# A change to a kernel

A Trainium2 kernel in raw Bass. Each change is traced through the code before it is run; then its result is given, and at the end why.

## The inputs

From the reference program:

~~~python
D_MODEL = 1024
BATCH = 1
SEQ = 256
DEPTH = 2
DEC_BATCH = 1
DEC_SEQ = 256
PAST_LEN = 128
GRID_W = 64
Q_BLOCK = 128
HEAD_DIM = 64
EPS = 1e-6
A_HEADS = 8
A_KV_HEADS = 2
A_GROUP = A_HEADS // A_KV_HEADS
A_WIDTH = A_HEADS * HEAD_DIM
A_KV_WIDTH = A_KV_HEADS * HEAD_DIM
ROT_FREQS = HEAD_DIM // 4
ROPE_THETA = 10000.0
B_HEADS = 4
B_V_DIM = 2 * HEAD_DIM
B_QK_WIDTH = B_HEADS * 2 * HEAD_DIM
B_WIDTH = B_HEADS * B_V_DIM
N_BRANCHES = 2
IN_COLS = A_WIDTH + 2 * A_KV_WIDTH + 2 * B_QK_WIDTH + B_WIDTH + N_BRANCHES * D_MODEL
REL_BUCKETS = 32
REL_MAX_DIST = 128
N_EXPERTS = 16
N_GROUPS = 4
EXPERTS_PER_GROUP = N_EXPERTS // N_GROUPS
TOP_K = 2
D_FF_EXPERT = 512
kernel_name = 'hybrid_gqa_diffattn_grouped_moe_encoder'
_drawn_inputs = setup_inputs
def setup_inputs(seed: int = 0) -> dict:
    key = jax.random.key(seed)
    ks = jax.random.split(key, 32)
    f32 = jnp.float32
    def nrm(k, shape, scale):
        return jax.random.normal(k, shape, f32) * scale
    return {
        'x_prompt': nrm(ks[0], (BATCH, SEQ, D_MODEL), 1.0),
        'x_sample': nrm(ks[1], (DEC_BATCH, DEC_SEQ, D_MODEL), 1.0),
        'c_prompt': nrm(ks[2], (BATCH, D_MODEL), 1.0),
        'c_sample': nrm(ks[3], (DEC_BATCH, D_MODEL), 1.0),
        'w_ada': nrm(ks[4], (DEPTH, D_MODEL, 6 * D_MODEL), 0.5 * D_MODEL ** -0.5),
        'b_ada': nrm(ks[5], (DEPTH, 6 * D_MODEL), 0.02),
        'norm_attn': 1.0 + nrm(ks[6], (DEPTH, D_MODEL), 0.02),
        'norm_ffn': 1.0 + nrm(ks[7], (DEPTH, D_MODEL), 0.02),
        'w_in': nrm(ks[8], (DEPTH, D_MODEL, IN_COLS), D_MODEL ** -0.5),
        'q_norm_a': 1.0 + nrm(ks[9], (DEPTH, HEAD_DIM), 0.02),
        'k_norm_a': 1.0 + nrm(ks[10], (DEPTH, HEAD_DIM), 0.02),
        'lambda_q1': nrm(ks[11], (DEPTH, HEAD_DIM), 0.1),
        'lambda_k1': nrm(ks[12], (DEPTH, HEAD_DIM), 0.1),
        'lambda_q2': nrm(ks[13], (DEPTH, HEAD_DIM), 0.1),
        'lambda_k2': nrm(ks[14], (DEPTH, HEAD_DIM), 0.1),
        'subln_b': 1.0 + nrm(ks[15], (DEPTH, B_V_DIM), 0.02),
        'rel_bias': nrm(ks[16], (REL_BUCKETS, B_HEADS), 0.5),
        'w_branch_a': nrm(ks[17], (DEPTH, A_WIDTH, D_MODEL), A_WIDTH ** -0.5),
        'w_branch_b': nrm(ks[18], (DEPTH, B_WIDTH, D_MODEL), B_WIDTH ** -0.5),
        'w_out': nrm(ks[19], (DEPTH, D_MODEL, D_MODEL), D_MODEL ** -0.5),
        'w_router': nrm(ks[20], (D_MODEL, N_EXPERTS), D_MODEL ** -0.5),
        'router_bias': nrm(ks[21], (N_EXPERTS,), 0.01),
        'w_gate': nrm(ks[22], (DEPTH, N_EXPERTS, D_MODEL, D_FF_EXPERT), D_MODEL ** -0.5),
        'w_up': nrm(ks[23], (DEPTH, N_EXPERTS, D_MODEL, D_FF_EXPERT), D_MODEL ** -0.5),
        'w_down': nrm(ks[24], (DEPTH, N_EXPERTS, D_FF_EXPERT, D_MODEL), D_FF_EXPERT ** -0.5),
        'final_norm': 1.0 + nrm(ks[25], (D_MODEL,), 0.02),
    }
def setup_inputs(seed=0):
    import zlib
    import numpy as np
    out = dict(_drawn_inputs(seed))
    spreads = {}
    factors = {'norm_attn': 3.598,
     'q_norm_a': 8.0,
     'k_norm_a': 5.418,
     'lambda_q1': 3.363,
     'lambda_k1': 3.605,
     'lambda_q2': 3.302,
     'lambda_k2': 3.561,
     'subln_b': 3.761,
     'final_norm': 2.797}
    for name, (base, spread) in spreads.items():
        noise = np.random.default_rng([zlib.crc32(name.encode()), seed]).standard_normal(out[name].shape)
        drawn = base * np.exp(spread * noise) if base else spread * noise
        out[name] = __import__('jax').numpy.asarray(drawn.astype(out[name].dtype))
    for name, factor in factors.items():
        out[name] = (out[name] * factor).astype(out[name].dtype)
    return out
~~~

## The kernel

This version passes the check below. Parts that the changes do not touch are left out, as marked.

~~~python
import math
from contextlib import ExitStack
import numpy as np
import concourse.bass as bass
from concourse import mybir
F32 = mybir.dt.float32
F32R = mybir.dt.float32r
I32 = mybir.dt.int32
ALU = mybir.AluOpType
ACT = mybir.ActivationFunctionType
AX = mybir.AxisListType.X
P = 128
D = 1024
KC = D // P
SEQ = 256
GROUPS = 2
TOK = SEQ * GROUPS
TT = TOK // P
# ... lines 19 to 26 left out
NE = 16
# ... lines 28 to 33 left out
MC = MODS * KC
# ... lines 35 to 51 left out
ADA_FIRST = 2 * KC // 4
ADA_ROUND = 4
# ... lines 54 to 169 left out
    for half in range(2):
# ... lines 171 to 204 left out
        bank = ring[k % len(ring)]
# ... lines 206 to 216 left out
def layer_uses(layer):
# ... lines 218 to 244 left out
    steps = list(merge_steps())
    for what, i in merge_order():
        gate, y, j = steps[i]
        if what == "turn_b":
# ... lines 249 to 260 stand in the diff
    yield "ranks", (1,)
    yield "map", (7,)
X_BANKS = ((6, 7), (2, 3), (0, 1), (4, 5))
def final_uses():
    for g in range(GROUPS):
        for half in range(2):
            yield ("gate_row", g, half), (0, 1, 4, 5)
# ... lines 268 to 274 stand in the diff
    layer_count = layer_uses_of[DEPTH - 1][1]
    final_use, _ = psum_uses(final_uses())
    final_use = {k: (b, n + layer_count[b]) for k, (b, n) in final_use.items()}
    ctx = ExitStack()
    with ctx:
        def sb(name, shape, dt=F32):
            return ctx.enter_context(nc.sbuf_tensor(name, shape, dt))
        def sem(name):
            return ctx.enter_context(nc.semaphore(name))
        h2_dram = nc.dram_tensor("rows_by_token", (TOK, D), F32, kind="Internal").ap()
        y_dram = nc.dram_tensor("y_by_choice", (2 * TOK, D), F32, kind="Internal").ap()
        rel_dram = nc.dram_tensor("bias_by_distance", (P, B_HEADS, 512), F32, kind="Internal").ap()
        with ExitStack() as under:
            ring = [under.enter_context(nc.sbuf_tensor(f"ring{s}", [P, 4096], F32)) for s in range(RING)]
            hT = under.enter_context(nc.sbuf_tensor("hT", [P, KC, TOK], F32))
        w_lo = [sb(f"w_lo{s}", [P, 4096], F32R) for s in range(4)]
        w_hi = sb("w_hi", [P, W_BUFS, KC, P], F32R)
        x_hi = sb("x_hi", [P, KC, TOK], F32R)
        x_lo = sb("x_lo", [P, KC, TOK], F32R)
        xT = sb("xT", [P, KC, TOK])
        bias = sb("bias", [P, B_HEADS, 2, SEQ])
# ... lines 296 to 302 left out
        def part(at, n):
            return z[:, at:at + n]
# ... lines 305 to 339 left out
        x_diag = part(11264, TOK).rearrange("p (t n) -> p t n", t=TT)
        x_rms = part(11776, 2 * TT).rearrange("p (i t) -> p i t", i=2)
        gate_rows = ring[1][:, 0:GROUPS * D].rearrange("p (g d) -> p g d", g=GROUPS)
        norm_row = ring[1][:, GROUPS * D:(GROUPS + 1) * D]
        gate_diag = ring[2][:, 0:GROUPS * D].rearrange("p (g c n) -> p g c n", g=GROUPS, c=KC)
        x_squares = ring[2][:, GROUPS * D:(GROUPS + 1) * D]
        with ExitStack() as under:
            tmp = under.enter_context(nc.sbuf_tensor("tmp", [P, 2, TOK], F32))
        br_hi = sb("br_hi", [P, 2, 4, P], F32R)
        root = sb("root", [P, 2, TOK])
        squares = root[:, :, SEQ:TOK]
        silu = tmp
        act_rows = root[:, 0, :]
        rstd = sb("rstd", [P, TOK])
        ka_turned = rstd
        params = sb("params", [P, DEPTH, PAR_W])
        cur = sb("cur", [P, PAR_W])
        cg = part(10248, GROUPS * KC).rearrange("p (g k) -> p g k", g=GROUPS)
        cs = sb("cs", [P, KC, 32 + GROUPS * (ADA_ROUND - 1)])
        cs_at = GROUPS * (ADA_ROUND - 1)
        mod = sb("mod", [P, MC, GROUPS])
# ... lines 361 to 366 stand in the diff
        nmax = sb("nmax", [P, 3, 2, 2])
        psums = sb("psums", [P, 3, 2, 2])
# ... lines 369 to 372 left out
        sc = part(10240, 64).rearrange("p (t e) -> p t e", t=TT)
        biased = part(10304, 64).rearrange("p (t e) -> p t e", t=TT)
# ... lines 375 to 381 stand in the diff
        beats = part(11392, 512).rearrange("p (i q a b) -> p i q a b", i=2, a=EPG, b=EPG)
        picked = part(11904, (TT + 1) * NE)
        rank = part(11984, (TT + 1) * NE)
# ... lines 385 to 390 stand in the diff
        reached = part(9216, 200).rearrange("p (m i) -> p m i", m=2 * TT)
        in_tile = part(9416, 192).rearrange("p (m i) -> p m i", m=2 * TT)
# ... lines 393 to 406 left out
        bank = [ctx.enter_context(nc.psum_tensor(f"bank{b}", [P, 512], F32)) for b in range(8)]
        def K(name, rows=P):
            at, n = CONST_COLS[name]
            return const[0:rows, at:at + n]
# ... lines 411 to 417 stand in the diff
            names += [f"nmax_{slot}", f"exp_{slot}", f"prob_{slot}", f"pT_{slot}"]
        S = {n: sem(n) for n in names}
        full = [sem(f"full{b}") for b in range(8)]
        free = [sem(f"free{b}") for b in range(8)]
        layer_sems = list(S.values()) + full + free
# ... lines 423 to 453 left out
        in_pool = sem("in_pool")
# ... lines 455 to 478 left out
        class Own:
            def __init__(self, eng, handle):
                self.eng, self.handle, self.n = eng, handle, 0
            def step(self, ins):
                ins.then_inc(self.handle, 1)
                self.n += 1
            def last(self):
                self.eng.wait_ge(self.handle, self.n)
            def upto(self, n):
                self.eng.wait_ge(self.handle, n)
        def wait_full(eng, use, key):
            b, n = use[key]
            eng.wait_ge(full[b], n + 1)
            return bank[b]
        def freed(ins, use, key):
            ins.then_inc(free[use[key][0]], 1)
        def pairs_of(eng):
            eng.wait_ge(S["plan_ready"], 1)
            before = eng.value_load(plan_i[0:1, 0:1], min_val=0, max_val=(DEPTH - 1) * MAX_TILES // 2)
            rest = eng.value_load(plan_i[0:1, 2:3], min_val=NE // 2 - 1, max_val=MAX_TILES // 2 - 1)
            return before, rest
        def pairs_until(eng, layer):
            eng.wait_ge(planned, layer + 1)
            return eng.value_load(plan_i[0:1, 1:2], min_val=0, max_val=(DEPTH - 1) * MAX_TILES // 2)
        def wait_landed(eng, layer, b):
# ... lines 504 to 506 left out
            eng.wait_ge(landed[s], layer * (16 * all_parts) + 16 * parts)
        def group_view(slot, b, c):
            n = W_IN[b][1] if b in W_IN else 512
            return slot[:, 0:KC * n].rearrange("p (k n) -> p k n", k=KC)[:, :, c * P:(c + 1) * P]
        def wait_h(eng, c):
# ... lines 512 to 518 stand in the diff
                dst = ring[SLOT[b]][:, :]
                if b.startswith("ada"):
                    src = t_in["w_ada"][layer:layer + 1, :, int(b[3:]) * 512:(int(b[3:]) + 1) * 512]\
# ... lines 522 to 609 left out
        def _(pe):
            mm = nc.tensor.matmul
            def take(use, key):
                b, n = use[key]
                if n:
                    pe.wait_ge(free[b], n)
                return bank[b]
            def done(use, key, ins):
                ins.then_inc(full[use[key][0]], 1)
            def keep_warm(out, n):
                for _ in range(n):
                    mm(out[:, 0:2 * P], K("ident"), const[:, 0:2 * P], start=True, stop=True)
# ... lines 622 to 660 left out
            def ada_rows(layer, i):
# ... lines 662 to 666 left out
                first, last = (i - nth, i - nth + ADA_ROUND - 1) if i >= ADA_FIRST else (i, i)
# ... lines 668 to 747 left out
            for layer in range(DEPTH):
# ... lines 749 to 882 left out
                for what, n in merge_order():
                    gate, y, j = steps[n]
                    if what == "turn_b":
                        ps = take(layer_use, ("turn_b", n))
                        pe.wait_ge(S["ob_ready"], n + 1)
                        for t in range(TT):
                            ins = nc.tensor.transpose(ps[:, t * P:(t + 1) * P], qbT[:, n, t * P:(t + 1) * P], K("ident"))
                        done(layer_use, ("turn_b", n), ins)
                        continue
                    if what == "gate":
# ... lines 893 to 896 left out
                        continue
                    if j == 0:
                        pe.wait_ge(S["o_lo_ready"], 4 if gate == "ga" else 8)
                    ps = take(layer_use, (y, j))
                    pe.wait_ge(S["br_lo_ready"], n + 1)
                    for k in range(4):
                        ins = mm3(ps[:, :], br_hi[:, n % 2, k, :], br_low[gate][:, k, j * P:(j + 1) * P],
                                  o_hi[gate][k], o_lo[gate][k], k == 0, k == 3)
# ... lines 905 to 942 stand in the diff
                            ins = nc.tensor.transpose(ps[:, q * P:(q + 1) * P], hT[:, 4 * half + q, t * P:(t + 1) * P],
                                                      K("ident"))
                        done(layer_use, ("rows", t, half), ins)
                def row_map():
                    ps = take(layer_use, "map")
                    pe.wait_ge(S["map_ready"], 1)
                    for m in range(2 * TT):
                        ins = mm(ps[:, 0:MAX_TILES], at_place[:, m, :], in_tile[:, m, :], start=(m == 0),
                                 stop=(m == 2 * TT - 1))
                    done(layer_use, "map", ins)
                ps = take(layer_use, "ranks")
                pe.wait_ge(S["pick_ready"], 1)
                width = (TT + 1) * NE
                mm(ps[:, 0:width], K("tri"), picked, start=True, stop=False)
                for k in range(1, TT + 1):
                    ins = mm(ps[:, k * NE:width], K("ones"), picked[:, 0:width - k * NE], start=False, stop=(k == TT))
                done(layer_use, "ranks", ins)
                pe.wait_ge(free[layer_use["mean2"][0]], layer_use["mean2"][1] + 1)
                keep_warm(bank[layer_use["mean2"][0]], 3)
# ... lines 962 to 1013 left out
                def expert(p, par, last=False):
                    n = (before + p) * 2 + par
                    ends_here = last and par == 1
                    first = 2 + 6 * par
# ... lines 1018 to 1072 left out
        def _(act):
            af = nc.scalar.activation
# ... lines 1075 to 1097 left out
            for t in range(TT):
                act.wait_ge(in_x[t], 16)
                af(x_square, got[0][:, t, :], ACT.Square, accum_out=x_rms[:, 0, t:t + 1]).then_inc(x_mean, 1)
# ... lines 1101 to 1103 left out
            af(cs[:, :, cs_at:cs_at + GROUPS].rearrange("p k g -> p g k"), cg[:, :, :], ACT.Silu).then_inc(silu_done, 1)
            af(x_rms[:, 1, :], x_rms[:, 0, :], ACT.Sqrt, bias=eps[:, 0:1], scale=1.0 / D).then_inc(x_mean, 1)
            def x_factors():
                act.wait_ge(x_rstd, 1)
                act.wait_ge(in_const, 16)
                for t in range(TT):
                    af(x_diag[:, t, :], K("ident"), ACT.Identity, scale=x_rms[:, 0, t:t + 1]).then_inc(x_diag_ready, 1)
                act.wait_ge(set_dve, 1)
                af(lam_s[0:1, 1, :, :], lam_s[0:1, 0, :, :], ACT.Exp).then_inc(set_act, 1)
# ... lines 1113 to 1120 left out
            def group_square(g, c):
# ... lines 1122 to 1124 left out
                af(hT[:, c, tok], xT[:, c, tok], ACT.Square).then_inc(S["sq_ready"], 1)
# ... lines 1126 to 1129 left out
            def norm_square(use, what, c, out):
                b, n = use[(what, c)]
                act.wait_ge(free[b], n + 1)
                af(out[:, c, :], xT[:, c, :], ACT.Square).then_inc(S["sq_ready"], 1)
            def high_part(layer, n):
# ... lines 1135 to 1140 left out
                nc.scalar.copy(w_hi[:, n % W_BUFS, :, :], group_view(ring[SLOT[b]], b, c)).then_inc(S["w_hi_ready"], 1)
            def weigh_first(layer, t):
                act.wait_ge(got_rows[t], layer * 16)
                af(got[0][:, t, :], got[0][:, t, :], ACT.Identity, scale=gw[:, 0, t:t + 1])\
                    .then_inc(S["got_weighed"], 1)
            def norm_split(layer):
                for what in SPLIT_ORDER:
                    c = int(what[1:])
                    if what[0] == "w":
                        if layer == 0:
                            high_part(layer, c)
                        continue
                    act.wait_ge(S["xn_ready"], c + 1)
                    for g in range(GROUPS):
                        tok = slice(g * SEQ, (g + 1) * SEQ)
                        h = hT[:, c, tok]
                        if c in SCALE_DVE:
                            ins = af(x_hi[:, c, tok], h, ACT.Identity, bias=mod[:, c, g:g + 1])
                        else:
                            ins = af(h, h, ACT.Identity, bias=mod[:, c, g:g + 1], scale=mul1[:, 0, c, g:g + 1])
                    if c not in SCALE_DVE:
                        ins.then_inc(S["h_ready_a"], 1)
# ... lines 1163 to 1170 stand in the diff
                        ins = af(h, h, ACT.Identity, bias=mod[:, 3 * KC + c, g:g + 1], scale=mul1[:, 1, c, g:g + 1])
                    ins.then_inc(S["h_ready_a"], 1)
            def ada_copy(i):
# ... lines 1174 to 1177 left out
                nc.scalar.copy(tmp[:, nth % 2, :], ps[:, :]).then_inc(S["ada_rows"], 1)
                act.wait_ge(S["ada_rows"], nth + 1)
                nc.scalar.sem_inc(free[layer_use[("ada_rows", i)][0]], 1)
            for layer in range(DEPTH):
# ... lines 1182 to 1187 left out
                if layer == 0:
                    for c in range(1, KC, 2):
                        ps = wait_full(act, use, ("back", c))
                        freed(nc.scalar.copy(xT[:, c, :], ps[:, :]), use, ("back", c))
# ... lines 1192 to 1227 left out
                for q in QKV_ORDER:
# ... lines 1229 to 1232 left out
                    elif q[:2] == "qa" or q == "ka":
# ... lines 1234 to 1237 left out
                        af(head_squares[:, r, :], ps[:, :], ACT.Square).then_inc(S["act_own"], 1)
                        roped += 1
                        af(dst, ps[:, :], ACT.Identity, scale=gamma).then_inc(S["act_own"], 1)
# ... lines 1241 to 1244 left out
                    elif q[:2] in ("qb", "kb"):
# ... lines 1246 to 1249 left out
                        nc.scalar.copy(dst, ps[:, :]).then_inc(S["act_own"], 1)
# ... lines 1251 to 1257 left out
                def branch_high(n):
# ... lines 1259 to 1265 left out
                    nc.scalar.copy(br_hi[:, n % 2, :, :], w[:, :, j * P:(j + 1) * P]).then_inc(S["br_hi_ready"], 1)
# ... lines 1267 to 1282 left out
                def turned_copy(k, slot):
                    name = "pT_" + ("a0", "a1", "b")[slot]
                    ps = wait_full(act, use, ("turn", k, slot))
                    nc.scalar.copy(pT[slot].rearrange("p k q -> p (k q)"), ps[:, :]).then_inc(S[name], 1)
# ... lines 1287 to 1322 left out
                for c in range(4):
                    nc.scalar.copy(o_hi["ga"][c], qaT[:, c, :]).then_inc(S["o_hi_ready"], 1)
                for n, (gate, y, j) in enumerate(steps):
# ... lines 1326 to 1329 left out
                    af(gates[:, n % 2, :], ps[:, :], ACT.Sigmoid).then_inc(S["gate_ready"], 1)
                    if 1 <= n <= 4:
                        turned = wait_full(act, use, ("turn_b", n - 1))
                        af(o_hi["gb"][n - 1], turned[:, :], ACT.Identity, scale=cur[:, PAR["subln"]:PAR["subln"] + 1])\
                            .then_inc(S["o_hi_ready"], 1)
# ... lines 1335 to 1340 left out
                for c in range(KC):
# ... lines 1342 to 1344 left out
                    nc.scalar.copy(x_hi[:, c, :], mT[:, c, :]).then_inc(S["x_hi_ready"], 1)
# ... lines 1346 to 1350 left out
                freed(af(tok_root2, ps[:, 0:TT], ACT.Sqrt, bias=eps[:, 0:1], scale=1.0 / D), use, "mean2")
                act.wait_ge(free[use["mean2"][0]], use["mean2"][1] + 1)
                nc.scalar.sem_inc(S["root_ready"], 1)
                af(warm[:, 0:1], eps[:, 0:1], ACT.Sigmoid)
                earlier = pairs_until(act, layer)
                act.wait_ge(w_landed[0][0], earlier * 16 + 16)
# ... lines 1357 to 1372 stand in the diff
                        nc.scalar.copy(rows_tok[:, t, half * 512:(half + 1) * 512], ps[:, :])\
# ... lines 1374 to 1380 stand in the diff
                        .then_inc(part_hi_ready, 1)
                before = earlier
                def high(k, p, par, h, buf, at):
# ... lines 1384 to 1386 left out
                    nc.scalar.copy(part_hi[buf], ring[EXPERT_SLOTS[par][k]][:, h * 2048:(h + 1) * 2048])\
                        .then_inc(part_hi_ready, 1)
                def rows_high(n, par):
                    act.wait_ge(xgT_done, n + 1)
                    for half in range(2):
                        ins = nc.scalar.copy(xg_hi[:, par, 4 * half:4 * half + 4, :].rearrange("p c n -> p (c n)"),
                                             bank[4 + half][:, :])
                    ins.then_inc(xg_hi_ready, 1)
                def places(p, par):
                    first = 2 + 6 * par
                    return (before + p) * 2 + par, (before + p) * 12 + first, [(first + 2 + i) % 4 for i in range(9)]
                def expert_begin(p, par, last=False):
# ... lines 1399 to 1403 left out
                    af(silu[:, par, :], bank[0][:, :], ACT.Silu).then_inc(silu_ready, 1)
# ... lines 1405 to 1409 left out
                def expert_end(p, par, last=False):
# ... lines 1411 to 1413 left out
                    nc.scalar.copy(aT_hi.rearrange("p f n -> p (f n)"), bank[6][:, :]).then_inc(aT_hi_ready, 1)
# ... lines 1415 to 1475 left out
        def _(dve):
# ... lines 1477 to 1486 left out
            def bias_table():
                dve.wait_ge(in_rel, 16 * 2)
                v.tensor_copy(relb_wide[0:BUCKETS, :, :],
                              relb[0:BUCKETS, :].unsqueeze(2).to_broadcast([BUCKETS, B_HEADS, P])).then_inc(set_bias, 1)
            def lam_products():
# ... lines 1492 to 1495 left out
                v.tensor_reduce(lam_s[0:1, 0, :, :], lam_pr[0:1, :, :, :], AX, ALU.add).then_inc(set_dve, 1)
# ... lines 1497 to 1526 left out
            def add_square(own, before, c):
# ... lines 1528 to 1530 left out
                first = mT[:, 0, :] if c == 1 else tmp[:, 0, :]
# ... lines 1532 to 1543 left out
            def norm_scale(c):
                if c not in SCALE_DVE:
                    v.tensor_tensor(hT[:, c, :], xT[:, c, :], rstd[:, :], ALU.mult).then_inc(S["xn_ready"], 1)
                    return
                for g in range(GROUPS):
                    tok = slice(g * SEQ, (g + 1) * SEQ)
                    ins = v.scalar_tensor_tensor(hT[:, c, tok], xT[:, c, tok], mul1[:, 0, c, g:g + 1], rstd[:, tok],
                                                 ALU.mult, ALU.mult)
                ins.then_inc(S["xn_ready"], 1)
            def norm_low(c):
                dve.wait_ge(S["x_hi_ready"], c + 1)
                if c not in SCALE_DVE:
                    v.tensor_tensor(x_lo[:, c, :], hT[:, c, :], x_hi[:, c, :].bitcast(F32), ALU.subtract)\
                        .then_inc(S["x_lo_ready"], 1)
                    return
                for g in range(GROUPS):
                    tok = slice(g * SEQ, (g + 1) * SEQ)
                    ins = v.scalar_tensor_tensor(x_lo[:, c, tok], hT[:, c, tok], mod[:, c, g:g + 1],
# ... lines 1562 to 1579 stand in the diff
                for n in range(ADA_ROUND if i >= ADA_FIRST else 1):
                    own.step(v.tensor_reduce(mod[:, 4 * (i + n):4 * (i + n) + 4, :],
                                             parts[:, :, n * GROUPS:(n + 1) * GROUPS, :], AX, ALU.add))
                own.last()
                v.sem_inc(free[layer_use[("ada_cols", i)][0]], 1)
            def ada_finish(own, which, m0, m1):
                bada = cur[:, PAR["b_ada"] + m0:PAR["b_ada"] + m1]
                own.step(v.tensor_tensor(mod[:, m0:m1, :], mod[:, m0:m1, :],
                                         bada.unsqueeze(2).to_broadcast([P, m1 - m0, GROUPS]), ALU.add))
# ... lines 1589 to 1591 left out
                own.step(v.scalar_tensor_tensor(mul1[:, which, :, :], mod[:, sc_:sc_ + KC, :], 1.0,
                                                cur[:, at:at + KC].unsqueeze(2).to_broadcast([P, KC, GROUPS]),
                                                ALU.add, ALU.mult))
                own.last()
                v.sem_inc(S["mod_ready"], 1)
            def group_rstd(own, g):
                b, n = layer_use[("sumsq", g)]
                dve.wait_ge(free[b], n + 1)
                tok = slice(g * SEQ, (g + 1) * SEQ)
# ... lines 1601 to 1608 left out
            def mix(t):
                dve.wait_ge(S["got_weighed"], t + 1)
                v.scalar_tensor_tensor(got[0][:, t, :], got[1][:, t, :], gw[:, 1, t:t + 1], got[0][:, t, :],
                                       ALU.mult, ALU.add).then_inc(S["mix_ready"], 1)
# ... lines 1613 to 1634 left out
            for layer in range(DEPTH):
# ... lines 1636 to 1686 left out
                for q in QKV_ORDER:
                    if q.startswith("rope"):
# ... lines 1689 to 1702 left out
                        v.tensor_tensor(x, tmp[:, 0, :], rstd[:, :], ALU.mult).then_inc(S["rope_done"], 1)
# ... lines 1704 to 1776 left out
                def pair_values_out(k):
                    c, g = PAIRS[k]
                    ps = wait_full(dve, use, ("pair_values", k))
                    v.tensor_copy(qaT[:, c, g * SEQ:(g + 1) * SEQ], ps[:, 0:SEQ]).then_inc(S["oa_ready"], 1)
# ... lines 1781 to 1803 left out
                def out_low(n):
                    dve.wait_ge(S["o_hi_ready"], n + 1)
                    if n < 4:
                        v.tensor_tensor(o_lo["ga"][n], qaT[:, n, :], o_hi["ga"][n].bitcast(F32), ALU.subtract)\
                            .then_inc(S["o_lo_ready"], 1)
                        return
                    b, uses = use[("turn_b", n - 4)]
                    v.scalar_tensor_tensor(o_lo["gb"][n - 4], bank[b][:, :], cur[:, PAR["subln"]:PAR["subln"] + 1],
                                           o_hi["gb"][n - 4].bitcast(F32), ALU.mult, ALU.subtract)\
                        .then_inc(S["o_lo_ready"], 1)
                    dve.wait_ge(S["o_lo_ready"], n + 1)
                    v.sem_inc(free[b], 1)
                def rows_scale(c):
                    rows = qbT[:, c, :].rearrange("p (g t d) -> p g t d", g=GROUPS, t=2)
                    factor = ob_rms[:, 0, :].rearrange("p (g c t) -> p c g t", g=GROUPS, c=B_HEADS)[:, c, :, :]
                    v.tensor_tensor(rows, rows, factor.unsqueeze(3).to_broadcast([P, GROUPS, 2, P]), ALU.mult)\
# ... lines 1820 to 1822 left out
                dve.wait_ge(S["ob_root"], 1)
                own.step(v.reciprocal(ob_rms[:, 0, :], ob_rms[:, 1, :]))
# ... lines 1825 to 1830 stand in the diff
                        .then_inc(S["x_lo_ready"], 1)
                for n, (gate, y, j) in enumerate(steps):
# ... lines 1833 to 1846 left out
                    if y == "yb":
# ... lines 1848 to 1850 left out
                        v.tensor_tensor(mT[:, j, :], mT[:, j, :], root[:, j % 2, :], ALU.add)\
                            .then_inc(S["m_ready"], 1)
                for c in range(4, KC):
                    merged_low(c)
                for j in range(KC):
# ... lines 1856 to 1861 stand in the diff
                dve.wait_ge(S["root_ready"], 1)
                own.step(v.reciprocal(tok_rstd2, tok_root2))
# ... lines 1864 to 1871 stand in the diff
                first_gate = EXPERT_SLOTS[0][0]
                def first_gate_low(h):
                    dve.wait_ge(part_hi_ready, earlier * 12 + h + 1)
# ... lines 1875 to 1881 stand in the diff
                own.step(v.tensor_tensor(biased[:, :, :], sc[:, :, :], rb[:, :].unsqueeze(1).to_broadcast([P, TT, NE]),
                                         ALU.add))
# ... lines 1884 to 1887 left out
                other, this = quad.unsqueeze(2).to_broadcast(pair), quad.unsqueeze(3).to_broadcast(pair)
                lower = K("lower").rearrange("p (a b) -> p a b", a=EPG)
# ... lines 1890 to 1932 left out
                own.step(v.tensor_tensor(over[0], over[0], over[1], ALU.add))
                own.last()
                own.step(v.tensor_reduce(sm[9], over[0].rearrange("p t a b -> p (t a) b"), AX, ALU.add))
                own.last()
                best_group = sm[9].unsqueeze(2).to_broadcast([P, TT * NG, EPG])
# ... lines 1938 to 1949 left out
                own.last()
                ps = wait_full(dve, use, "ranks")
                own.step(v.tensor_scalar(rank, ps[:, 0:(TT + 1) * NE], -float(P), None, ALU.add))
# ... lines 1953 to 1961 stand in the diff
                for k in (2, 3):
                    own.last()
                    own.step(v.scalar_tensor_tensor(sm[5], count, float((k - 1) * P), sm[5], ALU.is_gt, ALU.add))
# ... lines 1965 to 1967 left out
                for k in (1, 2, 4, 8):
                    own.last()
                    own.step(v.tensor_tensor(ends[:, 1 - a, 8:8 + NE], ends[:, a, 8:8 + NE],
                                             ends[:, a, 8 - k:8 + NE - k], ALU.add))
# ... lines 1972 to 1975 left out
                own.step(v.tensor_tensor(wide[:, 4, :, :], rank_in,
                                         K("expert_at").unsqueeze(1).to_broadcast([P, TT, NE]), ALU.add))
                own.last()
                own.step(v.scalar_tensor_tensor(sm[6], sm[6], float(P), K("later_at"), ALU.mult, ALU.add))
                own.last()
                own.step(v.scalar_tensor_tensor(wide[:, 2, :, :], rank_in, -0.5,
                                                sm[6].unsqueeze(1).to_broadcast([P, TT, NE]), ALU.is_ge, ALU.mult))
# ... lines 1983 to 2021 left out
                def expert(p, par, last=False):
                    n = (before + p) * 2 + par
                    ends_here = last and par == 1
                    first = 2 + 6 * par
# ... lines 2026 to 2112 left out
            def gated_sum(t):
# ... lines 2114 to 2117 left out
                dve.wait_ge(gate_rows_ready, 2 * GROUPS)
# ... lines 2119 to 2136 left out
        def _(pool):
            pool.wait_ge(landed[SLOT["kb"]], 32)
            pool.dma_start(const[:, HEAD_W:KEPT_W], t_in["const"][:, HEAD_W:KEPT_W]).then_inc(in_rest, 16)
            pool.dma_start(w_rout[:, :, :], t_in["w_router"].rearrange("(k p) e -> p k e", p=P)).then_inc(in_pool, 16)
            pool.dma_start(rb[:, :], t_in["router_bias"].partition_broadcast(P)).then_inc(in_pool, 16)
            for layer in range(DEPTH):
# ... lines 2143 to 2145 left out
                if layer == 0:
                    pool.wait_ge(rel_ready, 1)
                    pool.dma_start(rel_dram, rel_rows).then_inc(rel_out, 16)
                    pool.wait_ge(rel_out, 16)
                    for t in range(2):
# ... lines 2151 to 2156 stand in the diff
                def gather(par, index):
                    pool.indirect_dma_start(xg[:, par, :], None, h2_dram,
                                            bass.IndirectOffsetOnAxis(ap=index, axis=0),
                                            bounds_check=TOK - 1, oob_is_err=False).then_inc(xg_landed[par], 16)
                def scatter(par, index):
                    pool.indirect_dma_start(y_dram, bass.IndirectOffsetOnAxis(ap=index, axis=0), y_row[:, par, :],
                                            None, bounds_check=2 * TOK - 1, oob_is_err=False).then_inc(y_sent[par], 16)
# ... lines 2164 to 2177 left out
                def send(p, par):
                    index = index_of(1, p * 2 + par, par)
# ... lines 2180 to 2220 left out
~~~

## The check

Each version is built for the chip and then run in the instruction-level simulator with its race detector on. The run must end, and the outputs must be finite and agree with the reference within bounds. A version can fail by a data race, a semaphore race, a deadlock, NaN or inf, wrong values, a read of memory that it has not written, or a refusal by the build. The simulator fills memory that was never written with NaN and refuses most reads of bytes that still belong to an earlier tile.

## Change 1, to the kernel above

~~~diff
--- before.py
+++ after.py
@@ -249,12 +249,12 @@
             yield ("turn_b", i), (4, 5, 6, 7)
         else:
             yield (gate if what == "gate" else y, j), (0, 1, 2, 3)
+    yield "route_add", (1,)
     for j in range(KC):
         yield ("out", j), (4, 5, 6, 7)
+    yield "router", (0,)
     yield "mean2", (3,)
     yield "spread2", (2,)
-    yield "router", (0,)
-    yield "scores", (1,)
     for half in range(2):
         for t in range(TT):
             yield ("rows", t, half), (4, 5, 6, 7)
@@ -268,7 +268,8 @@
     for t in range(TT):
         for half in range(2):
             yield ("x_tok", t, half), (X_BANKS[t][half],)
-SHIFT_ACT = (0, 2, 4, 5, 7)
+SHIFT_ACT = (0, 1, 2, 3, 4)
+SHIFT_POOL = (5, 6, 7)
 SCALE_DVE = (0, 4)
 def build_trunk(nc, t_in, y_prompt, y_sample):
     layer_uses_of = [psum_uses(layer_uses(layer)) for layer in range(DEPTH)]
@@ -361,6 +362,9 @@
         mul1 = sb("mul1", [P, 2, KC, GROUPS])
         w_rout = sb("w_rout", [P, KC, NE])
         rb = sb("rb", [P, NE])
+        route_const = part(0, GROUPS * NE).rearrange("p (g e) -> p g e", g=GROUPS)
+        route_w = rstd[:, 0:GROUPS * KC * NE].rearrange("p (g k e) -> p g k e", g=GROUPS, k=KC)
+        route_a = rstd[:, GROUPS * KC * NE:2 * GROUPS * KC * NE].rearrange("p (g k e) -> p g k e", g=GROUPS, k=KC)
         lam_s = part(10264, 6 * DEPTH).rearrange("p (i v l) -> p i v l", i=3, v=2)
         eps = sb("eps", [P, 1])
         warm = sb("warm", [P, 1])
@@ -375,7 +379,6 @@
         small = part(10368, 160).rearrange("p (i e) -> p i e", i=10)
         wide = part(10528, 320).rearrange("p (i t e) -> p i t e", i=5, t=TT)
         pick = part(10848, 128).rearrange("p (i t e) -> p i t e", i=2, t=TT)
-        logits = part(12288, TOK)
         tok_root2 = part(12800, TT)
         tok_rstd2 = part(12808, TT)
         spread_diag = part(8192, TOK).rearrange("p (t n) -> p t n", t=TT)
@@ -385,6 +388,7 @@
         order_in = part(12064, 64)
         first_two = part(12128, 64)
         gw = sb("gw", [P, 2, TT])
+        wide_rstd = tmp[:, 1, :]
         in_first = tmp[:, 1, :].rearrange("p (t n) -> p t n", t=TT)
         slots = part(11368, 2 * TT).rearrange("p (i t) -> p i t", i=2)
         slot_place = part(11376, 4 * TT).rearrange("p (i m) -> p i m", i=2)
@@ -411,7 +415,7 @@
         names = ["mod_ready", "ada_rows", "x_hi_ready", "x_lo_ready", "w_hi_ready", "w_lo_ready",
                  "vaT_ready", "sq_ready", "sumsq_ready", "xn_ready", "h_ready_a", "h_ready_v", "qkb_ready",
                  "v_ready", "rope_in", "rope_done",                  "oa_ready", "ob_root", "got_weighed", "mix_ready", "ob_ready", "gate_ready", "m_ready", "br_hi_ready", "br_lo_ready",
-                 "o_hi_ready", "o_lo_ready", "logits_ready", "score_ready",
+                 "o_hi_ready", "o_lo_ready", "raw_ready", "score_ready", "route_ready", "spread_ready", "h_ready_p", "h_pool_own",
                  "rows_ready", "first_ready", "root_ready", "diag2_ready", "first_half", "first_hi", "first_lo", "pick_ready", "map_ready", "index_ready",
                  "act_own", "dve_own", "plan_ready"]
         for slot in ("a0", "a1", "b"):
@@ -512,7 +516,7 @@
             if c in SHIFT_ACT:
                 eng.wait_ge(S["h_ready_a"], KC - len(SCALE_DVE) + SHIFT_ACT.index(c) + 1)
             else:
-                eng.wait_ge(S["h_ready_v"], [k for k in range(KC) if k not in SHIFT_ACT].index(c) + 1)
+                eng.wait_ge(S["h_ready_p"], SHIFT_POOL.index(c) + 1)
         @block.sync
         def _(sp):
             def load(layer, b):
@@ -905,38 +909,43 @@
                     done(layer_use, (y, j), ins)
                 nc.tensor.drain().then_inc(used[SLOT["bra"]], 1)
                 nc.tensor.drain().then_inc(used[SLOT["brb"]], 1)
+                ps = take(layer_use, "route_add")
+                pe.wait_ge(S["route_ready"], 1)
+                done(layer_use, "route_add", mm(ps[:, 0:GROUPS * KC * NE], K("ones"),
+                                                route_a.rearrange("p g k e -> p (g k e)"), start=True, stop=True))
                 for j in range(KC):
                     b = f"wo{j // 4}"
                     in_group(("out", j), OUT_GROUPS + j, first=(j == 0), before=KC)
                     if j % 4 == 3:
                         nc.tensor.drain().then_inc(used[SLOT[b]], 1)
                 before = pairs_until(pe, layer)
+                raw = take(layer_use, "router")
+                def route(k):
+                    b, n = layer_use[("out", k)]
+                    pe.wait_ge(free[b], n + 1)
+                    for t in range(TT):
+                        ins = mm(raw[:, t * NE:(t + 1) * NE], xT[:, k, t * P:(t + 1) * P], route_w[:, t // 2, k, :],
+                                 start=(k == 0 and t == 0), stop=(k == KC - 1 and t == TT - 1))
+                    return ins
+                route(0)
+                route(1)
                 ps = take(layer_use, "mean2")
-                keep_warm(ps, 5)
                 pe.wait_ge(S["sumsq_ready"], 1)
                 for t in range(TT):
                     ins = mm(ps[:, t:t + 1], tmp[:, 0, t * P:(t + 1) * P], K("ones")[:, 0:1], start=True, stop=True)
                 done(layer_use, "mean2", ins)
+                route(2)
+                route(3)
                 ps = take(layer_use, "spread2")
-                keep_warm(ps, 4)
                 pe.wait_ge(S["diag2_ready"], 1)
                 done(layer_use, "spread2", mm(ps[:, :], K("ones"), spread_diag.rearrange("p t n -> p (t n)"),
                                               start=True, stop=True))
-                ps = take(layer_use, "router")
-                keep_warm(ps, 3)
-                pe.wait_ge(in_pool, 16 * 2)
-                for k in range(KC):
-                    wait_h(pe, k)
-                    j = 32 * (k % 4)
-                    ins = mm(ps[j:j + NE, :], w_rout[:, k, :], hT[:, k, :], start=(k < 4), stop=(k >= KC - 4))
+                for k in range(4, KC):
+                    ins = route(k)
                 done(layer_use, "router", ins)
-                ps = take(layer_use, "scores")
-                pe.wait_ge(S["logits_ready"], 1)
-                for t in range(TT):
-                    ins = mm(ps[:, t * NE:(t + 1) * NE], logits[:, t * P:(t + 1) * P], K("by_expert"),
-                             start=True, stop=True)
-                done(layer_use, "scores", ins)
                 for half in range(2):
+                    for k in range(4 * half, 4 * half + 4):
+                        wait_h(pe, k)
                     for t in range(TT):
                         ps = take(layer_use, ("rows", t, half))
                         for q in range(4):
@@ -1163,8 +1172,8 @@
                         act.wait_ge(S["h_ready_a"], [k for k in range(KC) if k not in SCALE_DVE].index(c) + 1)
                         ins = nc.scalar.copy(x_hi[:, c, :], hT[:, c, :])
                     ins.then_inc(S["x_hi_ready"], 1)
-            def norm_shift():
-                for n, c in enumerate(SHIFT_ACT):
+            def norm_shift(first, last):
+                for n, c in list(enumerate(SHIFT_ACT))[first:last]:
                     act.wait_ge(S["xn_ready"], KC + n + 1)
                     for g in range(GROUPS):
                         h = hT[:, c, g * SEQ:(g + 1) * SEQ]
@@ -1357,16 +1366,12 @@
                 def first_gate_high(h):
                     nc.scalar.copy(gate_hi_first[h], ring[EXPERT_SLOTS[0][0]][:, h * 2048:(h + 1) * 2048])\
                         .then_inc(part_hi_ready, 1)
-                first_gate_high(0)
-                norm_shift()
-                ps = wait_full(act, use, "router")
-                nc.scalar.copy(logits, ps[:, :]).then_inc(S["logits_ready"], 1)
-                act.wait_ge(S["logits_ready"], 1)
-                nc.scalar.sem_inc(free[use["router"][0]], 1)
-                ps = wait_full(act, use, "scores")
-                af(sc[:, :, :].rearrange("p t e -> p (t e)"), ps[:, 0:TT * NE], ACT.Sigmoid).then_inc(S["score_ready"], 1)
-                act.wait_ge(S["score_ready"], 1)
-                nc.scalar.sem_inc(free[use["scores"][0]], 1)
+                ps = wait_full(act, use, "spread2")
+                nc.scalar.copy(wide_rstd, ps[:, :]).then_inc(S["spread_ready"], 1)
+                norm_shift(0, 3)
+                act.wait_ge(S["raw_ready"], 1)
+                af(sc[:, :, :], sc[:, :, :], ACT.Sigmoid).then_inc(S["score_ready"], 1)
+                norm_shift(3, len(SHIFT_ACT))
                 for half in range(2):
                     for t in range(TT):
                         ps = wait_full(act, use, ("rows", t, half))
@@ -1374,7 +1379,8 @@
                             .then_inc(S["rows_ready"], 1)
                         act.wait_ge(S["rows_ready"], TT * half + t + 1)
                         nc.scalar.sem_inc(free[use[("rows", t, half)][0]], 1)
-                first_gate_high(1)
+                for h in range(2):
+                    first_gate_high(h)
                 act.wait_ge(w_landed[0][1], earlier * 16 + 16)
                 for h in range(2):
                     nc.scalar.copy(part_hi[h], ring[EXPERT_SLOTS[0][1]][:, h * 2048:(h + 1) * 2048])\
@@ -1562,18 +1568,23 @@
                                                  x_hi[:, c, tok].bitcast(F32), ALU.add, ALU.subtract)
                 ins.then_inc(S["x_lo_ready"], 1)
             def norm_apply(own, wide_rstd):
-                for c in range(KC):
-                    ins = v.tensor_tensor(hT[:, c, :], xT[:, c, :], wide_rstd[:, :], ALU.mult)
-                    if c in SHIFT_ACT:
-                        ins.then_inc(S["xn_ready"], 1)
-                        continue
-                    own.step(ins)
-                    own.last()
-                    for g in range(GROUPS):
-                        h = hT[:, c, g * SEQ:(g + 1) * SEQ]
-                        ins = v.tensor_scalar(h, h, mul1[:, 1, c, g:g + 1], mod[:, 3 * KC + c, g:g + 1],
-                                              ALU.mult, ALU.add)
-                    ins.then_inc(S["h_ready_v"], 1)
+                for c in SHIFT_ACT:
+                    v.tensor_tensor(hT[:, c, :], xT[:, c, :], wide_rstd[:, :], ALU.mult).then_inc(S["xn_ready"], 1)
+            def route_inputs():
+                dve.wait_ge(in_pool, 16 * 2)
+                every = [P, KC, NE]
+                for g in range(GROUPS):
+                    v.tensor_tensor(route_w[:, g, :, :], w_rout[:, :, :],
+                                    mul1[:, 1, :, g].unsqueeze(2).to_broadcast(every), ALU.mult)
+                for g in range(GROUPS):
+                    ins = v.tensor_tensor(route_a[:, g, :, :], w_rout[:, :, :],
+                                          mod[:, 3 * KC:4 * KC, g].unsqueeze(2).to_broadcast(every), ALU.mult)
+                ins.then_inc(S["route_ready"], 1)
+            def route_sum(use):
+                ps = wait_full(dve, use, "route_add")
+                v.tensor_reduce(route_const[:, :, :], ps[:, 0:GROUPS * KC * NE]
+                                .rearrange("p (g k e) -> p g e k", g=GROUPS, k=KC), AX, ALU.add)\
+                    .then_inc(free[use["route_add"][0]], 1)
             def ada_sum(own, i):
                 ps = wait_full(dve, layer_use, ("ada_cols", i))
                 parts = ps[:, :].rearrange("p (q j r) -> p q r j", q=4, j=4)
@@ -1825,6 +1836,7 @@
                 own.last()
                 for c in range(B_HEADS):
                     rows_scale(c)
+                route_inputs()
                 def merged_low(c):
                     dve.wait_ge(S["x_hi_ready"], KC + c + 1)
                     v.tensor_tensor(x_lo[:, c, :], mT[:, c, :], x_hi[:, c, :].bitcast(F32), ALU.subtract)\
@@ -1856,6 +1868,8 @@
                     add_gated(use, ("out", j), j, 0)
                     if OUT_GROUPS + W_BUFS + j < len(W_GROUPS):
                         low_part(OUT_GROUPS + W_BUFS + j)
+                    if j == 0:
+                        route_sum(use)
                     if j > 0:
                         add_square(own, 2 * KC * min(layer, 1), j - 1)
                 add_square(own, 2 * KC * min(layer, 1), KC - 1)
@@ -1864,8 +1878,19 @@
                 own.last()
                 v.tensor_tensor(spread_diag, K("ident").unsqueeze(1).to_broadcast([P, TT, P]),
                                 tok_rstd2.unsqueeze(2).to_broadcast([P, TT, P]), ALU.mult).then_inc(S["diag2_ready"], 1)
-                norm_apply(own, wait_full(dve, use, "spread2"))
-                own.last()
+                ps = wait_full(dve, use, "spread2")
+                dve.wait_ge(S["spread_ready"], 1)
+                norm_apply(own, ps)
+                ps = wait_full(dve, use, "router")
+                rowed = [P, TT, NE]
+                dve.wait_ge(free[use["route_add"][0]], use["route_add"][1] + 1)
+                own.step(v.tensor_tensor(sc[:, :, :], ps[:, 0:TT * NE].rearrange("p (t e) -> p t e", t=TT),
+                                         tok_rstd2.unsqueeze(2).to_broadcast(rowed), ALU.mult))
+                own.last()
+                v.sem_inc(free[use["router"][0]], 1)
+                by_group = sc[:, :, :].rearrange("p (g t) e -> p g t e", g=GROUPS)
+                v.tensor_tensor(by_group, by_group, route_const[:, :, :].unsqueeze(2).to_broadcast([P, GROUPS, 2, NE]),
+                                ALU.add).then_inc(S["raw_ready"], 1)
                 dve.wait_ge(S["xn_ready"], KC + len(SHIFT_ACT))
                 v.sem_inc(free[use["spread2"][0]], 1)
                 earlier = pairs_until(dve, layer)
@@ -1875,7 +1900,6 @@
                     cols = slice(h * 2048, (h + 1) * 2048)
                     v.tensor_tensor(w_low[first_gate][:, cols], ring[first_gate][:, cols], gate_hi_first[h].bitcast(F32),
                                     ALU.subtract).then_inc(part_lo_ready, 1)
-                first_gate_low(0)
                 own.step(v.memset(picked[:, TT * NE:(TT + 1) * NE], 0.0))
                 dve.wait_ge(S["score_ready"], 1)
                 dve.wait_ge(in_pool, 16 * 2)
@@ -1953,9 +1977,11 @@
                 dve.wait_ge(S["pick_ready"], 1)
                 own.last()
                 v.sem_inc(free[use["ranks"][0]], 1)
+                dve.wait_ge(S["h_ready_p"], len(SHIFT_POOL))
                 for t in range(TT):
                     v.tensor_scalar(in_first[:, t, :], K("place"), rank[:, t * NE:t * NE + 1],
                                     picked[:, t * NE:t * NE + 1], ALU.is_equal, ALU.mult).then_inc(S["first_ready"], 1)
+                first_gate_low(0)
                 count = rank[:, TT * NE:(TT + 1) * NE]
                 rank_in = rank[:, 0:TT * NE].rearrange("p (t e) -> p t e", t=TT)
                 own.step(v.tensor_scalar(sm[5], count, 0.0, None, ALU.is_gt))
@@ -2151,6 +2177,15 @@
                         src = bass.AP(tensor=rel_dram.tensor, offset=SEQ - 1 - t * P,
                                       ap=[[B_HEADS * 512 - 1, P], [512, B_HEADS], [1, SEQ]])
                         pool.dma_start(bias[:, :, t, :], src).then_inc(rel_back, 16)
+                pool.wait_ge(S["spread_ready"], 1)
+                for c in SHIFT_POOL:
+                    nc.gpsimd.tensor_tensor(hT[:, c, :], xT[:, c, :], wide_rstd, ALU.mult).then_inc(S["h_pool_own"], 1)
+                    pool.wait_ge(S["h_pool_own"], SHIFT_POOL.index(c) + 1)
+                    for g in range(GROUPS):
+                        h = hT[:, c, g * SEQ:(g + 1) * SEQ]
+                        ins = nc.gpsimd.tensor_scalar(h, h, mul1[:, 1, c, g:g + 1], mod[:, 3 * KC + c, g:g + 1],
+                                                      ALU.mult, ALU.add)
+                    ins.then_inc(S["h_ready_p"], 1)
                 for t in range(TT):
                     pool.wait_ge(S["rows_ready"], TT + t + 1)
                     pool.dma_start(h2_dram[t * P:(t + 1) * P, :], rows_tok[:, t, :]).then_inc(h2_out, 16)
~~~

### Trace

1. The hunks in order.
- `layer_uses`: `route_add` on bank 1 before the `out` uses; `router` (bank 0) moves before `mean2`; `scores` goes.
- `SHIFT_ACT = (0..4)`, `SHIFT_POOL = (5, 6, 7)`.
- `route_const = part(0, 32)`; `route_w`, `route_a` are columns 0:256 and 256:512 of `rstd`.
- `logits` removed; `wide_rstd = tmp[:, 1, :]`, the same bytes as `in_first`.
- New semaphores `raw_ready`, `route_ready`, `spread_ready`, `h_ready_p`, `h_pool_own`; `wait_h` uses `h_ready_p`.
- PE: `route_add` matmul; `route(k)` from `xT` into bank 0; `wait_h` moves to the `rows` loop.
- ACT: `norm_shift(first, last)`; copy of bank 2 into `wide_rstd`; Sigmoid in place on `sc`; `first_gate_high(0)` moves later.
- DVE: shorter `norm_apply`; `route_inputs`, `route_sum`; `sc` built from bank 0; wait on `h_ready_p`; `first_gate_low(0)` moves later.
- Pool: normalises chunks 5, 6, 7 of `hT`.

2. Shapes. `GROUPS*KC*NE` = 2·8·16 = 256, so `route_w` and `route_a` fill the 512 columns of `rstd` exactly. The `route_add` output is 256 columns and `raw` is 64; both fit one bank. Pool's operands (`hT`, `xT`, `wide_rstd`, `mul1`, `mod`) are all SBUF, as GpSimd needs. `tensor_tensor(sc, ps, tok_rstd2)` has one PSUM input. Matmul operands are fp32 SBUF.

3. Algebra. h = x·rstd·mul1 + shift, so logit = rstd·Σ x·(mul1·w) + Σ shift·w. `route_w` holds w·mul1[:, 1], `route_a` holds w·mod[3KC:4KC]. `K("ones")` against `route_a` sums partitions, and `route_sum` reduces over k. `tok_rstd2[p, t]` is per token, since `mean2` writes `ps[:, t:t+1]` from token columns t·128. `t // 2` gives groups 0, 0, 1, 1. This matches the old logits.

4. Accumulation in bank 0. Does `start=(k == 0 and t == 0)` leave stale sums? The Trainium skill, PSUM page, states that the first-flagged matmul clears the written-bits of the whole bank on the quadrants written. So k=0, t=1..3 overwrite columns 16:64 and k=1..7 add. The `mean2` and `spread2` starts in between hit banks 3 and 2 and leave bank 0's bits alone.

5. Writing `rstd` in `route_inputs`. Are earlier readers done? The printed last reader is the DVE rope line, and `ka_turned = rstd` is read in attention; those lines are left out. `route_inputs` follows `dve.wait_ge(S["ob_root"], 1)`. `route_ready` rides on the fourth instruction only. PE reads `route_a` after that wait, and reads `route_w` later still, after `free` of the `out` banks. No fault is printed here.

6. Bank 1. `take` waits `free[1]` ≥ n, DVE waits `full[1]` ≥ n+1, and the reduce increments `free[1]`. `ranks` then takes bank 1 at n+1, one use earlier on the bank as with `scores` before. `dve.wait_ge(free[route_add], n+1)` orders `route_const` before its read. Who else uses `part(0, 32)` is left out.

7. `route(k)` waits `free[b]` ≥ n+1 of `("out", k)`, the condition `norm_square` uses before reading `xT[:, c, :]`. Banks run 4, 5, 6, 7, 4, 5, 6, 7, each with its own n. No cycle appears: `out` frees do not depend on `mean2`.

8. Bank 2, the `spread2` use. ACT:
`ps = wait_full(act, use, "spread2")`, then `nc.scalar.copy(wide_rstd, ps[:, :]).then_inc(S["spread_ready"], 1)`.
Could ACT and DVE read bank 2 together? DVE has `dve.wait_ge(S["spread_ready"], 1)` before `norm_apply(own, ps)`, so ACT's read is complete first. `free[2]` rises after `xn_ready` ≥ 13, behind both readers. The collision is closed by that wait.

9. The write to `tmp[:, 1, :]`. Earlier users on DVE come before `sumsq_ready` and `diag2_ready`, which precede `full[2]`. PE's `mean2` reads `tmp[:, 0, :]` only. Pool reads `wide_rstd` after `spread_ready`. `in_first` overwrites it after `dve.wait_ge(S["h_ready_p"], 3)`, and each Pool multiply completed under `h_pool_own`. ACT's `silu` half 1 comes in the expert phase, behind the `rows` uses, which need `h_ready_p`.

10. Counts. `xn_ready` is 8 after the first norm; `norm_apply` adds five, 9..13, for c = 0..4; `norm_shift` waits 9, 10, 11, then 12, 13. `h_ready_a` is 6 after the first norm, then 7..11, matching `wait_h` for c = 0..4. `h_ready_p` gives 1, 2, 3 for c = 5, 6, 7. Half 0 waits 7..10; half 1 waits 11 and then 1, 2, 3.

11. Pool's inputs. `xT[:, 5..7]`: the `out` writes precede the squares, `sumsq_ready`, `mean2`, `spread2`, `spread_ready`. `hT[:, 5..7]` earlier readers lie on the same chain. `mul1` and `mod` were finished under `own.last()` on DVE before `diag2_ready`. The read after write inside Pool is covered by `h_pool_own`, and the two groups touch disjoint columns. With layer 1 the same values hold if the new names reset; they are in `S`, hence in `layer_sems`. The reset lines are left out.

12. `sc`. DVE waits `full[0]`, writes `sc`, `own.last()`, frees bank 0, adds `route_const`, raises `raw_ready`. ACT waits `raw_ready`, writes the Sigmoid, and DVE reads after `score_ready`. `tok_rstd2` was closed by its `own.last()`. A cycle? `raw_ready` needs `route(7)`, which needs nothing from ACT past the `mean2` Sqrt; `xn_ready` ≥ 13 is DVE's own. None found.

13. The moved `first_gate_high(0)` and `first_gate_low(0)`. DVE now waits `part_hi_ready` ≥ earlier·12 + 1 after the `first_ready` increments. ACT raises it after all eight `rows` copies. PE issues `rows` before `ranks`, and `ranks` is already complete when DVE reaches that wait, so all transposes are issued. Rows 0..3 use banks 4..7, rows 4..7 wait on frees from ACT alone. ACT reaches `first_gate_high(0)` without DVE. `map_ready` comes later on DVE, and ACT's printed lines before the copy do not need it. The `w_landed[0][0]` wait stays above. The order of increments (gate 0, gate 1, then two more) is unchanged.

14. Removed blocks. The `in_pool` wait on PE goes, but PE no longer reads `w_rout`; DVE waits `in_pool` ≥ 32 in `route_inputs`. The `own.last()` after `norm_apply` goes with the steps it covered. `h_ready_v` loses its second-norm increments and its only printed waiter. `keep_warm` on bank 3 after `ranks` keeps its wait on `free[3]`.

15. Weighing. Each new access traced has an ordering line, the counts agree and the algebra holds. The riskiest printed accesses are the second reader of bank 2, closed by `dve.wait_ge(S["spread_ready"], 1)`, and the reuse of `tmp[:, 1, :]`, closed by `dve.wait_ge(S["h_ready_p"], len(SHIFT_POOL))`. What remains open lies in unseen lines: other users of `part(0, 32)` and of `rstd`. A data race there is possible, but no printed line shows one. The forecast is a pass.

Verdict before the run: it passes the check (chance of passing: 66 in 100).

### Result

The version passed the check. It also gave the right result on a Trainium2 chip.

## Why change 1 passed

A near version failed with a data race:

~~~text
PsumBankConflict: PSUM bank conflict (core 0): Activation READ(bank2) and the earlier DVE READ(bank2) both use PSUM bank 2, partitions 0-31, and nothing orders them: the earlier instruction is DVE instruction #373 and engine Activation is only synchronized with DVE instructions through #368.
Prior Instruction I-8887 : DVE TensorTensor out=[dt.float32@hT_set+2048:[[4096, 128], [1, 512]]] in=[dt.float32@xT_set+2048:[[4096, 128], [1, 512]], dt.float32@bank2_set:[[512, 128], [1, 512]]] op=AluOpType.mult  update:S[xn_ready]++1
[cut]
~~~

From that version to this one:

~~~diff
--- before.py
+++ after.py
@@ -926,5 +926,5 @@
                     for t in range(TT):
                         ins = mm(raw[:, t * NE:(t + 1) * NE], xT[:, k, t * P:(t + 1) * P], route_w[:, t // 2, k, :],
-                                 start=(k == 0 and t == 0), stop=(k == KC - 1))
+                                 start=(k == 0 and t == 0), stop=(k == KC - 1 and t == TT - 1))
                     return ins
                 route(0)
@@ -1879,5 +1879,7 @@
                 v.tensor_tensor(spread_diag, K("ident").unsqueeze(1).to_broadcast([P, TT, P]),
                                 tok_rstd2.unsqueeze(2).to_broadcast([P, TT, P]), ALU.mult).then_inc(S["diag2_ready"], 1)
-                norm_apply(own, wait_full(dve, use, "spread2"))
+                ps = wait_full(dve, use, "spread2")
+                dve.wait_ge(S["spread_ready"], 1)
+                norm_apply(own, ps)
                 ps = wait_full(dve, use, "router")
                 rowed = [P, TT, NE]
@@ -1891,5 +1893,4 @@
                                 ALU.add).then_inc(S["raw_ready"], 1)
                 dve.wait_ge(S["xn_ready"], KC + len(SHIFT_ACT))
-                dve.wait_ge(S["spread_ready"], 1)
                 v.sem_inc(free[use["spread2"][0]], 1)
                 earlier = pairs_until(dve, layer)
~~~

The weakest place is PSUM bank 2, the `spread2` use. The change gives it a second reader, `nc.scalar.copy(wide_rstd, ps[:, :])` on ACT, beside DVE's `norm_apply`. The deciding rule comes from the Trainium skill, PSUM — Partial Sum Buffer: two engines may not touch one bank and quadrant at the same time, and two reads collide as well. The message states the same rule.

Both engines wait on `full[2]`, which orders each after PE but not after the other. In the near version `dve.wait_ge(S["spread_ready"], 1)` stood just before `v.sem_inc(free[use["spread2"][0]], 1)`. There it guarded the reuse of the bank but not the two readers.

The message names I-8887, a DVE multiply of `xT` by `bank2` into `hT_set+2048` that raises `xn_ready`. This is `norm_apply`, likely c = 4 (4·512 = 2048). The five instructions after #368, through #373, match the five chunks of `SHIFT_ACT`. The Activation read is likely the copy.

Here the wait precedes `norm_apply(own, ps)`, and `spread_ready` is attached to the copy itself, so ACT's read has completed before DVE's first read. `free[2]` still follows both readers, after `xn_ready` ≥ 13. The near version on a chip: not run.

The trace in hindsight. Step 8 decided it: it found the two readers of bank 2 and closed them with `dve.wait_ge(S["spread_ready"], 1)`, the wait whose late position failed in the near version. No step's conclusion was found false, but step 13's "ACT reaches `first_gate_high(0)` without DVE" is worded too broadly: ACT first waits on `xn_ready` and `raw_ready`, which DVE raises before its own wait on `part_hi_ready`, so no cycle follows.

Some steps rested on left-out lines: 5 (readers of `rstd`), 6 (users of `part(0, 32)`), 7 and 13 (bank order of the ring), 9 (earlier users of `tmp[:, 1, :]`) and 11 (earlier readers of `hT`, semaphore resets). Step 12's cycle check did not mention that `raw_ready` also stands behind ACT's `spread_ready`; the run ended, so no cycle formed. The race detector reported nothing on `rstd` or `part(0, 32)`, which settles those doubts for the check.

To carry over. When a change adds a second engine as reader of the same PSUM bank and quadrant, check that one reader is ordered after the other's completion before its first read. A shared wait on the matmul, or a wait placed only before the bank is freed, does not order them.
